# A change to a kernel

A Trainium2 kernel in raw Bass. Each change is traced through the code before it is run; then its result is given, and at the end why.

## The inputs

From the reference program:

~~~python
D_MODEL = 1024
BATCH = 1
SEQ = 512
DEPTH = 1
CHUNK = 64
N_HEADS = 8
HEAD_DIM = 64
D_ATTN = N_HEADS * HEAD_DIM
LEFT_CHUNKS = 8
BAND = (LEFT_CHUNKS + 1) * CHUNK
REL_CLIP = 128
N_REL = 2 * REL_CLIP + 1
D_CONV = D_MODEL // 2
CONV_W = 31
N_BRANCH = 2
D_IN = 2 * D_CONV + 3 * D_ATTN + N_BRANCH * D_MODEL
PEER_HEADS = 8
PEER_NKEYS = 128
PEER_N = PEER_NKEYS * PEER_NKEYS
PEER_DQ = 256
PEER_DH = PEER_DQ // 2
PEER_TOPK = 16
PEER_BLOCK = 128
EPS = 1e-6
NEG_INF = -1e30
kernel_name = 'hybrid_conv_chunkattn_peer_adaln'
_drawn_inputs = setup_inputs
def setup_inputs(seed: int = 0) -> dict:
    key = jax.random.key(seed)
    ks = jax.random.split(key, 24)
    f32 = jnp.float32
    def nrm(k, shape, scale):
        return jax.random.normal(k, shape, f32) * scale
    L, D = DEPTH, D_MODEL
    return {
        'x': nrm(ks[0], (BATCH, SEQ, D), 1.0),
        'c': nrm(ks[1], (BATCH, D), 1.0),
        'w_ada': nrm(ks[2], (L, D, 6 * D), 0.5 * D ** -0.5),
        'b_ada': nrm(ks[3], (L, 6 * D), 0.02),
        'norm1_g': 1.0 + nrm(ks[4], (L, D), 0.1),
        'norm2_g': 1.0 + nrm(ks[5], (L, D), 0.1),
        'w_in': nrm(ks[6], (L, D, D_IN), D ** -0.5),
        'conv_dw': nrm(ks[7], (L, CONV_W, D_CONV), CONV_W ** -0.5),
        'conv_b': nrm(ks[8], (L, D_CONV), 0.02),
        'conv_ln_g': 1.0 + nrm(ks[9], (L, D_CONV), 0.1),
        'conv_ln_b': nrm(ks[10], (L, D_CONV), 0.02),
        'w_conv_out': nrm(ks[11], (L, D_CONV, D), D_CONV ** -0.5),
        'q_norm_g': 1.0 + nrm(ks[12], (L, HEAD_DIM), 0.1),
        'k_norm_g': 1.0 + nrm(ks[13], (L, HEAD_DIM), 0.1),
        'rel_bias': nrm(ks[14], (L, N_HEADS, N_REL), 0.5),
        'w_attn_out': nrm(ks[15], (L, D_ATTN, D), D_ATTN ** -0.5),
        'w_out': nrm(ks[16], (L, D, D), D ** -0.5),
        'peer_wq': nrm(ks[17], (L, D, PEER_HEADS * PEER_DQ), D ** -0.5),
        'peer_keys': nrm(ks[18], (L, PEER_HEADS, 2, PEER_NKEYS, PEER_DH), PEER_DH ** -0.5),
        'peer_u': nrm(ks[19], (L, PEER_N, D), D ** -0.5),
        'peer_v': nrm(ks[20], (L, PEER_N, D), PEER_HEADS ** -0.5),
    }
def setup_inputs(seed=0):
    import zlib
    import numpy as np
    out = dict(_drawn_inputs(seed))
    spreads = {}
    factors = {'b_ada': 4.096,
     'norm1_g': 4.14,
     'norm2_g': 2.697,
     'conv_b': 8.0,
     'conv_ln_g': 4.216,
     'conv_ln_b': 23.077,
     'q_norm_g': 8.0,
     'k_norm_g': 8.0,
     'rel_bias': 4.995}
    for name, (base, spread) in spreads.items():
        noise = np.random.default_rng([zlib.crc32(name.encode()), seed]).standard_normal(out[name].shape)
        drawn = base * np.exp(spread * noise) if base else spread * noise
        out[name] = __import__('jax').numpy.asarray(drawn.astype(out[name].dtype))
    for name, factor in factors.items():
        out[name] = (out[name] * factor).astype(out[name].dtype)
    return out
~~~

## The kernel

This version passes the check below. Parts that the changes do not touch are left out, as marked.

~~~python
from contextlib import ExitStack
import numpy as np
import concourse.bass as bass
from concourse import mybir
ACT = mybir.ActivationFunctionType
ALU = mybir.AluOpType
AX = mybir.AxisListType
F32 = mybir.dt.float32
F32R = mybir.dt.float32r
U32 = mybir.dt.uint32
BF16 = mybir.dt.bfloat16
F16 = mybir.dt.float16
P = 128
T = 512
D = 1024
DC = D // P
# ... lines 17 to 25 left out
NKEY = 128
# ... lines 27 to 35 left out
PAR_COLS = _at
GLU0, QK0, V0, MIX0 = 0, 8, 16, 20
GATES_FIRST = 5
MIX = []
# ... lines 40 to 50 left out
TB = 32
# ... lines 52 to 56 left out
ND = T - P
# ... lines 58 to 95 left out
ADA = 6 * DC
ADA_FIRST = 2 * DC
SH_ROW = 4
QUAD = 4
ADA_ORDER = (8, 4, 9, 10, 5, 11, 6, 12, 7, 13, 14, 15)
assert sorted(ADA_ORDER) == list(range(SH_ROW, ADA_FIRST))
# ... lines 102 to 108 stand in the diff
            return ctx.enter_context(nc.sbuf_tensor("sb_" + name, shape, dt))
        def sem(name):
            return ctx.enter_context(nc.semaphore(name))
        w_hi = sb("w_hi", [P, RING, 1024], F32R)
# ... lines 113 to 120 left out
        par = sb("par", [P, PAR_COLS])
        const = sb("const", [P, 5 * P])
        ones = sb("ones", [P, P])[:, :]
        htok = sb("htok", [P, D])
# ... lines 125 to 127 left out
        scr = sb("scr", [P, 13952])
# ... lines 129 to 133 left out
        def col(name, i=0, n=1):
            return par[:, COL[name][0] + i:COL[name][0] + i + n]
        def at(off, shape):
            n = int(np.prod(shape))
            v = scr[:, off:off + n]
# ... lines 139 to 152 left out
        cond2 = at(6272, [1024])
        pt = at(r1, [2, TT, T])
        gate = at(r1, [DC, T])
        sq = at(11392, [2, T])
        rstd = at(12416, [T])
        cond = at(0, [1024])
# ... lines 159 to 164 stand in the diff
            return at(11392 + h % 2 * (TT * (TT + 1) // 2 * P) + q * (q + 1) // 2 * P, [(q + 1) * P])
        tmp = at(12928, [2, T])
        scores = at(0, [TT, 2 * PH, NKEY])
        keys = at(8192, [2 * PH, NKEY])
# ... lines 169 to 181 left out
        rank_eq = scr[:, 8192:8192 + 1024].bitcast(BF16)
        rank_of = scr[:, 9216:9216 + 1024].bitcast(BF16)
        ident16 = scr[:, 13056:13056 + P // 2].bitcast(BF16)
# ... lines 185 to 195 left out
        bw = scr[:, 11392:11392 + P * PARTS].bitcast(F16).rearrange("p (s n m t) -> p s n m t", s=2, m=PARTS, t=HB)
        ijb = scr[:, 10240:10624].bitcast(F16).rearrange("p (n m t) -> p n m t", m=2, t=HB)
# ... lines 198 to 228 left out
        bank = [ctx.enter_context(nc.psum_tensor(f"bank{b}", [P, 512], F32)) for b in range(8)]
# ... lines 230 to 233 left out
        UB = bank[4:8]
        par_in = sem("par_in")
        ones_ok = sem("ones_ok")
        x_in = [sem(f"x_in{i}") for i in range(2)]
        selt_in = sem("selt_in")
# ... lines 239 to 244 stand in the diff
        dg_ok = sem("dg_ok")
        nb_ok = sem("nb_ok")
# ... lines 247 to 253 stand in the diff
        old_in = [sem(f"old_in{i}") for i in range(2)]
        new_in = [sem(f"new_in{i}") for i in range(2)]
        at_in = [sem(f"at_in{i}") for i in range(2)]
        a_out = [sem(f"a_out{i}") for i in range(2)]
        gw_out = [sem(f"gw_out{i}") for i in range(2)]
        out_in = [sem(f"out_in{i}") for i in range(2)]
        w_round = sem("w_round")
# ... lines 261 to 266 stand in the diff
        sq_ok = sem("sq_ok")
        sa_ok = sem("sa_ok")
        sq_used = sem("sq_used")
        ms_ok = sem("ms_ok")
        rt_early = sem("rt_early")
        rt_ok = sem("rt_ok")
        a_pre = sem("a_pre")
# ... lines 274 to 331 left out
        def sums_read(n):
            if n < QK0:
                return (sig_ok if n % 2 == 0 else u_ok), n // 2 + 1
            if n < V0:
                return sq_ok, DC + n - QK0 + 1
            if n < MIX0:
                return v_ok, n - V0 + 1
            if n < WOUT0:
                kind = MIX[n - MIX0]
                return (m_ok, kind[1] + 1) if kind[0] == "out" else (sig_ok, CC + 2 * kind[1] + kind[2] + 1)
# ... lines 342 to 344 left out
        def _(sp):
            for i in range(2):
                half = slice(i * DC // 2, (i + 1) * DC // 2)
                sp.dma_start(x[:, half, :], x_d[half].rearrange("c p t -> p c t")).then_inc(x_in[i], 16)
            def load(n, slot, src):
                if not isinstance(n, int) or n >= RING:
                    sp.wait_ge(w_split, n - RING + 1)
                return sp.dma_start(stage[:, slot, :], src.rearrange("a p n -> p (a n)"))
            def sh_load(k):
                sp.dma_start(sh_w[:, k, :], w_sh[k]).then_inc(sh_in[k], 16)
            def ada_load(n):
                if n >= 4:
                    sp.wait_ge(ada_used, n - 3)
# ... lines 358 to 374 stand in the diff
            for n in range(3, ADA_FIRST - SH_ROW):
                ada_load(n)
            with sp.Fori(1, FRONT // RING) as turn:
                for slot in range(RING):
                    load(turn * RING + slot, slot, w_front[bass.ds(turn * RING + slot, 1)]).then_inc(w_in[slot], 16)
            with sp.Fori(0, G_FIRST // RING) as turn:
                for slot in range(RING):
                    load(turn * RING + (FRONT + slot), slot, u_d[bass.ds(turn * RING + slot, 1)]).then_inc(w_in[slot], 16)
            def gate_write(part):
                sp.wait_ge(g_cp, (part + 1) * (TB // 4))
                sp.dma_start(g_d[:, :, part:part + 1, :].rearrange("a p n m -> p a (n m)"),
                             gb[:, part % 2, :, :].rearrange("p (a b) t -> p a (b t)", b=4)).then_inc(gw_out[part % 2], 16)
            for q in range(G_FIRST, EARLY):
                load(FRONT + q, q % RING, u_d[q:q + 1]).then_inc(w_in[q % RING], 16)
# ... lines 389 to 391 left out
            load(FUSED, FUSED % RING, u_d[EARLY:EARLY + 1]).then_inc(w_in[FUSED % RING], 16)
            def tile_free(lap, first):
                if not first:
                    sp.wait_ge(c_mul, lap * (2 * LAP) - 2 * LAP)
            def old_g(lap, s, first=False):
                tile_free(lap, first)
                sp.dma_start(tiles[s][0], g_d[bass.ds(lap, 1)].rearrange("a p n m -> p (a n m)")).then_inc(old_in[s], 16)
            def new_g(lap, s, first=False):
                tile_free(lap, first)
                sp.dma_start(tiles[s][1], g_d[bass.ds(lap + EARLY // LAP, 1)].rearrange("a p n m -> p (a n m)")
                             ).then_inc(new_in[s], 16)
            def old_a(lap, s, first=False):
                tile_free(lap, first)
                for i in range(2):
                    sp.wait_ge(a_out[i], lap * (16 * LAP // 2) + 16 * LAP // 2)
                sp.dma_start(a_old[s], a_d[bass.ds(lap * LAP, LAP)].rearrange("a p t -> p a t")).then_inc(at_in[s], 16)
            def lap_loads(lap, s, first=False, last=False):
# ... lines 409 to 411 left out
                for k in range(LAP):
                    unit_load(3 * k, v_d[bass.ds(lap * LAP + k, 1)])
# ... lines 414 to 416 left out
                    if not (last and k == LAP - 1):
                        unit_load(3 * k + 1, u_d[bass.ds(lap * LAP + (EARLY + 1 + k), 1)])
                    if first and k == 0:
                        for i in range(2):
                            sp.wait_ge(gw_out[i], 16 * ND // TB // 2)
# ... lines 422 to 426 left out
                    if k == 1 and last:
                        sp.wait_ge(c_mul, 2 * LAP * (LAPS - 1))
                        sp.wait_ge(x2_out, 16)
                        sp.dma_start(xend, x2_d.rearrange("c p t -> p c t")).then_inc(x2_in, 16)
                    unit_load(3 * k + (1 if last and k == LAP - 1 else 2), v_d[bass.ds(lap * LAP + (EARLY + k), 1)])
            lap_loads(0, 0, first=True)
            with sp.Fori(0, LAPS // 2 - 1) as j:
# ... lines 434 to 436 left out
            for m in range(DC):
                sp.wait_ge(fin_ok, m + 1)
                sp.dma_start(out_d[m], xend[:, m, :]).then_inc(out_in[m % 2], 16)
            for i in range(2):
# ... lines 441 to 446 stand in the diff
                if h in (2, 3):
                    pool.wait_ge(qkn_ok, DC)
                elif h >= 4:
                    pool.wait_ge(sb_ok, PAIR * (h // 2 - 1))
                pool.dma_start(toeps[h % 4], toep_d[:, h, :]).then_inc(toep_in[h % 2], 16)
# ... lines 452 to 457 stand in the diff
                pool.dma_start(ada2[:, n % 2, :], w_ada[n - SH_ROW]).then_inc(ada2_in[n % 2], 16)
            pool.wait_ge(m_ok, DC)
            pool.dma_start(keys[:, :, :], keys_d).then_inc(keys_in, 16)
            def split_unit(n, slot):
                pool.wait_ge(w_round, n + 1)
                if isinstance(n, int):
                    pool.wait_ge(w_split, n)
                else:
                    pool.nop(nofuse=True)
                nc.gpsimd.tensor_tensor(w_lo[:, slot, :], stage[:, slot, :], w_hi[:, slot, :].bitcast(F32),
                                        ALU.subtract).then_inc(w_split, 1)
            for n in range(POOL_FIRST, WQ0 + 4):
                split_unit(n, n % RING)
            pool.wait_ge(a_pre, 2 * DC)
            pool.dma_start(x2_d.rearrange("c p t -> p c t"), x[:, :, :]).then_inc(x2_out, 16)
            with pool.Fori(WQ0 // RING + 1, POOL_LAST // RING) as turn:
                for slot in range(RING):
                    split_unit(turn * RING + slot, slot)
            pool.wait_ge(x2_out, 16)
            pool.wait_ge(idx_ok, 1)
            v_rows_d = v_d.rearrange("j i d -> (j i) d")
            def gather(slot, which, k):
                pool.indirect_dma_start(row(slot), None, v_rows_d if which else u_rows_d,
# ... lines 481 to 500 left out
        def round_unit(act, n, slot):
            act.wait_ge(w_in[slot], 16 * (n // RING + 1) if isinstance(n, int) else n[1])
            nn = n if isinstance(n, int) else n[0]
            if not isinstance(n, int) or n >= RING:
                act.wait_ge(w_used, nn - RING + 1)
# ... lines 506 to 514 stand in the diff
                if used > 0:
                    act.wait_ge(sq_used, used)
                nc.scalar.activation(sq[:, squares % 2, :], src, ACT.Square).then_inc(sq_ok, 1)
                squares += 1
            def norm_square(m, k):
                if m >= 2:
                    act.wait_ge(sa_ok, k * (DC - 2) + max(m - 2, 1))
                square(x[:, m, :], squares - 1 if m < 2 else 0)
            for m in range(DC):
# ... lines 524 to 531 stand in the diff
                act.wait_ge(ms_ok, n)
# ... lines 533 to 543 stand in the diff
                act.wait_ge(n_pre, done + m + 1)
                nc.scalar.activation(wide[:, m, :], wide[:, m, :], ACT.Identity, scale=scale, bias=shift
                                     ).then_inc(a_pre, 1)
                act.wait_ge(a_pre, done + m + 1)
                nc.scalar.activation(act_hi[:, m, :], wide[:, m, :], ACT.Copy).then_inc(a_hi, 1)
                hi += 1
            for m in range(DC):
                act.wait_ge(mod_ok, m + 1)
# ... lines 552 to 558 stand in the diff
                act.wait_ge(w_used, n + 1)
                if n < QK0:
                    if n % 2 == 0:
                        i = n // 2
                        if i >= 2:
                            act.wait_ge(u_ok, i - 1)
                        nc.scalar.activation(tmp[:, i % 2, :], pb, ACT.Sigmoid).then_inc(sig_ok, 1)
                elif n < V0:
                    nc.scalar.activation(wide[:, n - QK0, :], pb, ACT.Copy).then_inc(qk_ok, 1)
                    square(pb, squares - 1)
            for n in range(V0 + 1):
                if n >= 1:
                    evac(n - 1)
# ... lines 572 to 577 stand in the diff
                else:
                    act.wait_ge(w_used, MIX0)
                nc.scalar.activation(vtok[:, tt, :], UB[tt][:, :], ACT.Copy).then_inc(v_ok, 1)
            for s in range(HEADS * TT + LAG + 1):
# ... lines 582 to 586 left out
                if s in AHEAD:
                    round_unit(act, MIX0 + AHEAD.index(s), (MIX0 + AHEAD.index(s)) % RING)
                r = s - LAG
                if 0 <= r < HEADS * TT:
# ... lines 591 to 595 left out
                    nc.scalar.activation(pt[:, h % 2, 0:q + 1, q * P:(q + 1) * P],
                                         UB[r % 2][:, 0:n].rearrange("p (b q) -> p b q", q=P),
                                         ACT.Copy).then_inc(pt_ok, 1)
                if r in [PAIR * k + BEHIND - 2 for k in range(1, TT)]:
                    pair = r // PAIR - 1
                    act.wait_ge(o_ok, PAIR * (pair + 1))
                    nc.scalar.activation(mix_hi[:, CC + pair, :], UB[2 + pair % 2][:, :], ACT.Copy).then_inc(a_hi, 1)
                    hi += 1
# ... lines 604 to 612 stand in the diff
                    _, m, br = kind
                    act.wait_ge(w_used, n + 1)
                    nc.scalar.activation(gate[:, m, :] if br else wide[:, m, :], UB[n % 4][:, :], ACT.Sigmoid).then_inc(sig_ok, 1)
            for n in range(MIX0, WOUT0):
# ... lines 617 to 621 left out
                round_unit(act, n + 3, (n + 3) % RING)
# ... lines 623 to 626 left out
                if n == Y_OUT - 2:
                    for i in range(CC):
                        act.wait_ge(y_nrm, i + 1)
                        nc.scalar.activation(y[:, i, :], y[:, i, :], ACT.Silu, scale=col("ln_g", i),
# ... lines 631 to 643 left out
            for n in range(WOUT0, WQ0):
# ... lines 645 to 648 left out
                round_unit(act, n + 3, (n + 3) % RING)
            nc.scalar.activation(small[:, 43:44], ones[:, 0:1], ACT.Sqrt).then_inc(rt_early, 1)
# ... lines 651 to 653 left out
            for m in range(DC):
                norm_chunk(m, DC, small[:, 16 + m:17 + m], mod[:, 3 * DC + m:3 * DC + m + 1])
                if m in (5, DC - 1):
                    half = int(m == DC - 1)
                    act.wait_ge(ht_ok, 4 * half + 4)
                    nc.scalar.activation(htok[:, half * 512:half * 512 + 512], XB[half][:, :], ACT.Copy).then_inc(ht_cp, 1)
            def wq_evac(c):
# ... lines 661 to 664 left out
                nc.scalar.activation(qf[:, c % 2, :], UB[n % 4][:, :], ACT.Copy).then_inc(qf_ok, 1)
# ... lines 666 to 669 left out
            for c in range(2 * PH):
                if c >= 1:
                    wq_evac(c - 1)
                round_unit(act, WQ0 + c + 3, (WQ0 + c + 3) % RING)
# ... lines 674 to 678 left out
            nc.scalar.activation(rank_of.rearrange("p (r c) -> p r c", c=P),
                                 iota16.rearrange("p (r o) -> p r o", o=1).to_broadcast([P, TOPK, P]),
                                 ACT.Copy).then_inc(ro_ok, 1)
            def slab(t, per, b, first=False):
                q = t * per + b
                if not first:
# ... lines 685 to 688 left out
                    nc.scalar.activation(ga[:, k % 2, :], UB[k][:, 0:ND], ACT.Gelu).then_inc(ge_ok, 1)
                turns = t * (per // 4) + (FRONT // RING + 1 + (b + 3) // 4)
                round_unit(act, (q + (FRONT + 3), turns * 16), (b + 3) % RING)
                if not first:
                    act.wait_ge(ge_ok, q)
                    src, dst = ga[:, k % 2, :], a_d[bass.ds(q - 1, 1)].rearrange("a p t -> p (a t)")
                    act.dma_start(dst, src).then_inc(a_out[k % 2], 16)
            def list_copies(tt, pos):
                act.wait_ge(ijt_ok, tt + 1)
                for c in range(3):
                    src = UB[pos][:, c * P:(c + 1) * P]
# ... lines 700 to 733 left out
            def gelu_new(q, par, unit):
                act.wait_ge(w_used, unit + 1)
                nc.scalar.activation(ga[:, par, :], bank[6 + par][:, 0:ND], ACT.Gelu).then_inc(ge_ok, 1)
            def gelu_dots(lap, par):
                act.wait_ge(row_used, lap_used(lap) + (2 * PICKS_LAP - 2))
                nc.scalar.activation(g3[:, bass.ds(lap * PICKS_LAP + EARLY_DOTS, PICKS_LAP)], dot8[:, par, :], ACT.Gelu
# ... lines 740 to 745 left out
            def lap_ops(j, off, dots=True, last=False):
# ... lines 747 to 749 left out
                def round_at(c):
                    if not (last and c > 3 * LAP - 2):
                        round_unit(act, (unit(c), lap * (16 * 3 * LAP // RING) + 16 * ((STEP0 + c) // RING + 1)), (STEP0 + c) % RING)
# ... lines 753 to 774 left out
            for half in range(2):
                for tt in (0, 2):
                    act.wait_ge(o_sum, half * DT + tt + 1)
                    nc.scalar.activation(oend[:, tt, half * 512:half * 512 + 512], bank[half * DT + tt][:, :],
                                         ACT.Copy).then_inc(o_cp[half], 1)
        @block.vector
        def _(dve):
# ... lines 782 to 790 left out
            def split_unit(n, slot):
                dve.wait_ge(w_round, n + 1)
                nc.vector.tensor_tensor(w_lo[:, slot, :], stage[:, slot, :], w_hi[:, slot, :].bitcast(F32),
                                        ALU.subtract).then_inc(w_split, 1)
# ... lines 795 to 799 left out
                lo += 1
            def ada_unit(n, src, by, arrived, value):
                dve.wait_ge(arrived, value)
                nc.vector.tensor_tensor_reduce(src, src, by, 1.0, 0.0, ALU.mult, ALU.add,
# ... lines 804 to 810 stand in the diff
            def ada_first(c):
                n = ADA_ORDER.index(c)
                ada_unit(c, ada[:, n % 4, :], cond, ada_in[n % 4], 16 * (n // 4 + 1))
            def add_squares(m, k):
# ... lines 815 to 822 left out
            dve.wait_ge(par_in, 32)
            link(nc.vector.tensor_scalar(small[:, 40:41], col("qg"), HD ** -0.5, None, ALU.mult))
            link(nc.vector.tensor_scalar(small[:, 48:48 + DC], col("b_ada", DC, DC), 1.0, None, ALU.add))
            def norm_scale(width):
                count["ms"] = count.get("ms", 0) + 1
# ... lines 828 to 834 stand in the diff
                                        ).then_inc(ms_ok, 1)
                dve.wait_ge(rt_ok, count["ms"])
                link(nc.vector.reciprocal(small[:, 36:36 + TT], small[:, 32:32 + TT]))
# ... lines 838 to 844 stand in the diff
                ada_first(DC + m)
                dve.wait_ge(ada_used, ADA_ORDER.index(DC + m) + 1)
                nc.vector.scalar_tensor_tensor(out=small[:, 8 + m:9 + m], in0=mod[:, DC + m:DC + m + 1],
                                               scalar=small[:, 48 + m:49 + m], in1=col("g1", m),
                                               op0=ALU.add, op1=ALU.mult).then_inc(mod_ok, 1)
            def shift_col(m):
# ... lines 851 to 875 stand in the diff
                for k in range(first, min(first + n, CC * TAPS)):
                    pair, k2 = divmod(k, 2 * TAPS)
                    w, i = k2 // 2, 2 * pair + k2 % 2
                    src, wt = u[:, i, w:w + T], col("dw", i * TAPS + w)
                    if w == 0:
                        dve.wait_ge(u_ok, i + 1)
                        dve.wait_ge(msk_ok, 1)
                        ins = nc.vector.tensor_scalar(y[:, i, :], src, wt, col("conv_b", i), ALU.mult, ALU.add)
                    else:
                        dve.wait_ge(tap_ok, k - 1)
                        ins = nc.vector.scalar_tensor_tensor(out=y[:, i, :], in0=src, scalar=wt, in1=y[:, i, :],
                                                             op0=ALU.mult, op1=ALU.add)
                    ins.then_inc(tap_ok, 1)
                return first + n
            done = 0
            for n in range(MIX0):
                if QUAD - 2 <= n <= V0:
                    split_unit(n + 2, (n + 2) % RING)
                if n == V0:
                    split_unit(n + 3, (n + 3) % RING)
                j = n - 1
                if 0 <= j < QK0 and j % 2 == 1:
                    i = j // 2
                    dve.wait_ge(w_used, j + 1)
                    dve.wait_ge(sig_ok, i + 1)
# ... lines 901 to 907 stand in the diff
                                            ).then_inc(ms_ok, 1)
                    dve.wait_ge(rt_ok, 2)
                    nc.vector.reciprocal(rstd[0:16, :], rstd[0:16, :]).then_inc(ms_ok, 1)
                if n > V0:
                    for m in range((n - V0 - 1) * 3, min((n - V0) * 3, 8)):
                        dve.wait_ge(rb_ok, m + 1)
                        dve.wait_ge(qk_ok, m + 1)
                        nc.vector.scalar_tensor_tensor(out=wide[:, m, :], in0=wide[:, m, :],
# ... lines 916 to 924 stand in the diff
                nc.vector.tensor_tensor(mix_lo[:, CC + pair, :], UB[2 + pair % 2][:, :],
                                        mix_hi[:, CC + pair, :].bitcast(F32), ALU.subtract).then_inc(a_lo, 1)
                lo += 1
            for s in range(HEADS * TT + 4):
# ... lines 929 to 951 left out
            def merge(m):
                n = MIX0 + MIX.index(("out", m))
                dve.wait_ge(w_used, n + 1)
                dve.wait_ge(sig_ok, CC + 2 * m + 2)
                a = mark(nc.vector.tensor_tensor(wide[:, m, :], wide[:, m, :], UB[n % 4][:, :], ALU.mult))
                b = mark(nc.vector.tensor_tensor(gate[:, m, :], gate[:, m, :], XB[m % 2][:, :], ALU.mult))
                dve.wait_ge(step, b)
# ... lines 959 to 964 stand in the diff
                done = conv(done, 6)
            dve.wait_ge(tap_ok, CC * TAPS)
            nc.vector.memset(small[:, 60:61], 0.0).then_inc(conv_ok, 1)
            dve.wait_ge(y_sum, 1)
# ... lines 969 to 971 left out
            split_unit(Y_SUM + 3, (Y_SUM + 3) % RING)
# ... lines 973 to 976 left out
            for n in range(Y_SQ + 3, Y_OUT + 1):
                split_unit(n, n % RING)
            for i in range(CC):
                lo_part(mix_lo[:, i, :], y[:, i, :], mix_hi[:, i, :])
            split_unit(Y_OUT + 1, (Y_OUT + 1) % RING)
            ada_at = ADA_FIRST
            for n in range(Y_OUT, WOUT0):
                split_unit(n + 2, (n + 2) % RING)
# ... lines 985 to 997 left out
            dve.wait_ge(ada_used, n1 - SH_ROW)
# ... lines 999 to 1002 left out
            for n in range(WOUT0, WQ0 + 1):
                if n < WQ0:
                    split_unit(n + 2, (n + 2) % RING)
                    ada_rest(ADA_FIRST + n - MIX0)
                m = n - 1 - WOUT0
                if m >= 0:
                    dve.wait_ge(w_used, n)
                    nc.vector.scalar_tensor_tensor(out=x[:, m, :], in0=UB[(n - 1) % 4][:, :],
                                                   scalar=mod[:, 2 * DC + m:2 * DC + m + 1], in1=x[:, m, :],
                                                   op0=ALU.mult, op1=ALU.add).then_inc(x2_ok, 1)
                if m >= 2:
                    add_squares(m - 1, 1)
# ... lines 1015 to 1021 stand in the diff
                if m >= 2:
                    lo_part(act_lo[:, m - 2, :], wide[:, m - 2, :], act_hi[:, m - 2, :])
            def first_level(tt, h):
                if h == 0 and tt == 0:
                    dve.wait_ge(a_lo, lo)
# ... lines 1027 to 1046 left out
            def topk_pair(units):
                last = {}
                for u_, (tt, h) in enumerate(units):
                    chains = first_level(tt, h)
                    dve.wait_ge(step, max(chains.values()))
                    for a0, na, nb, off in CAND:
                        a = sv[:, tt, 2 * h, a0:a0 + na].rearrange("p (k o) -> p k o", o=1).to_broadcast([P, na, nb])
                        b = sv[:, tt, 2 * h + 1, 0:nb].rearrange("p (o k) -> p o k", o=1).to_broadcast([P, na, nb])
# ... lines 1055 to 1072 left out
            def below_top(tt):
                link(nc.vector.tensor_copy(small[:, 80 + PH * tt:80 + PH * tt + PH], top[:, tt, :, 0]))
                nc.vector.tensor_tensor(top[:, tt, :, :], top[:, tt, :, :],
                                        small[:, 80 + PH * tt:80 + PH * tt + PH].rearrange(
                                            "p (h o) -> p h o", o=1).to_broadcast([P, PH, TOPK]), ALU.subtract
                                        ).then_inc(tk_ok, 1)
            def indices(tt, piece):
# ... lines 1080 to 1102 left out
                if part < 2 and rest == 2:
                    link(nc.vector.tensor_tensor(rank_eq.rearrange("p (r c) -> p r c", c=P),
                                                 rank[:, part:part + 1, :].to_broadcast([P, TOPK, P]),
# ... lines 1106 to 1108 left out
                    link(nc.vector.tensor_tensor(by_head, by_head, six.to_broadcast([P, TOPK, TOPK, PH]), ALU.mult))
# ... lines 1110 to 1119 left out
                if part == 2:
# ... lines 1121 to 1124 left out
                    nc.vector.tensor_tensor(ijw[tt % 2][:, 2, :].rearrange("p (k h) -> p h k", h=PH), e,
                                            small[:, 72:80].rearrange("p (h o) -> p h o", o=1).to_broadcast(
# ... lines 1127 to 1148 left out
            for piece in range(7):
                if piece % 2 == 0:
                    split_unit(POOL_LAST + piece // 2, (POOL_LAST + piece // 2) % RING)
# ... lines 1152 to 1159 left out
            link(nc.vector.tensor_copy(iota2, iota.rearrange("p (o i b) -> p o i b", o=1, b=1).to_broadcast([P, 1, P, 2])))
            def hot_batch(it, n, first):
# ... lines 1162 to 1166 left out
                nc.vector.tensor_tensor(hot_ij[s].rearrange("p c a i b -> p (c a) i b"), iota2.to_broadcast([P, HB, P, 2]),
                                        numbers.to_broadcast([P, HB, P, 2]), ALU.is_equal).then_inc(i2_ok, 1)
                dve.wait_ge(i2_ok, it * TURN_BATCHES + (n + 1))
                hot_j = hot_ij[s][:, 1:2, :, :, :].to_broadcast([P, PARTS, HB // 2, P, 2])
                nc.vector.tensor_tensor(hot_w[:, s, :, :, :, :], hot_j,
                                        parts.rearrange("p (m a) o b -> p m a o b", m=PARTS).to_broadcast([P, PARTS, HB // 2, P, 2]), ALU.mult
# ... lines 1173 to 1205 left out
            def g_turn(it, first):
                weight_parts(it)
                for b in range(G_UNITS):
                    split_unit(it * G_UNITS + (FRONT + G_FIRST + b + 2), (FRONT + G_FIRST + b + 2) % RING)
# ... lines 1210 to 1213 left out
            for n in (4, 5):
                split_unit(POOL_LAST + n, (POOL_LAST + n) % RING)
            for it in range(G_TURNS):
                g_turn(it, it == 0)
            for b in range(EARLY - G_LAST):
                split_unit(FRONT + G_LAST + b + 2, (FRONT + G_LAST + b + 2) % RING)
# ... lines 1220 to 1222 left out
            split_unit(FUSED + 2, (FUSED + 2) % RING)
            old_product(0, 0, 1, 0, 0)
            c_low(0, 0)
            def lap_ops(j, off, dots=True, last=False):
                lap, s = j * 2 + off, off % 2
                turns, turns1 = j + (off // 2 + 1), j + ((off + 1) // 2 + 1)
                def split_at(c):
                    if not (last and c > 3 * LAP - 2):
                        split_unit(lap * (3 * LAP) + (STEP0 + c), (STEP0 + c) % RING)
# ... lines 1232 to 1276 left out
            for half in range(2):
                dve.wait_ge(o_sum, half * DT + 2)
                nc.vector.tensor_copy(oend[:, 1, half * 512:half * 512 + 512], bank[half * DT + 1][:, :]).then_inc(o_cp[half], 1)
                if half == 0:
                    dve.wait_ge(x2_in, 16)
                for m in range(half * DC // 2, (half + 1) * DC // 2):
# ... lines 1283 to 1287 left out
        def _(pe):
            sums = 0
            def sum_squares(m, n, lhs=None, out=None):
                nonlocal sums
                pe.wait_ge(sq_ok, sums + 1)
                nc.tensor.matmul(STAT[:, :] if out is None else out, ones if lhs is None else lhs,
# ... lines 1294 to 1305 left out
            def unit(n, squares={}):
# ... lines 1307 to 1309 left out
                product(UB[n % 4][:, :], n % RING, range(DC), act_hi, act_lo, squares=squares).then_inc(w_used, 1)
            def chunk(n, width, dc, first_lo):
                pe.wait_ge(a_lo, first_lo + dc + 1)
                w = slice(dc * P, (dc + 1) * P)
                for j in range(n, n + width):
# ... lines 1315 to 1318 left out
                    out = UB[j % 4][:, :]
# ... lines 1320 to 1324 left out
            def norm_sums(k):
                nonlocal sums
                pe.wait_ge(sa_ok, (k + 1) * (DC - 2))
                for tt in range(TT):
                    nc.tensor.matmul(STAT[:, tt:tt + 1], sqsum[k][:, tt * P:(tt + 1) * P], ones[:, 0:1], start=True, stop=True)
                sums += DC
                pe.wait_ge(sq_ok, sums)
                for tt in range(TT):
                    last = nc.tensor.matmul(STAT[:, TT + tt:TT + tt + 1], sq[:, 1, tt * P:(tt + 1) * P], ones[:, 0:1],
                                            start=True, stop=True)
                last.then_inc(sq_used, DC)
            def norm_spread(k):
                for tt in range(TT):
                    pe.wait_ge(dg_ok, k * TT + tt + 1)
                    last = nc.tensor.matmul(STAT[:, tt * P:(tt + 1) * P], ones, rstd[:, tt * P:(tt + 1) * P],
                                            start=True, stop=True)
                last.then_inc(nb_ok, 1)
            def shift_rows(k):
                pe.wait_ge(sh_in[k], 16)
                last = nc.tensor.matmul(SHR[0:1, 0:SH_ROW * P], cond_col[:, k:k + 1], sh_w[:, k, :],
                                        start=(k == 0), stop=(k == DC - 1))
                if k == DC - 1:
                    last.then_inc(sh_sum, 1)
            def keep_warm(n, k):
# ... lines 1349 to 1359 stand in the diff
            pe.wait_ge(par_in, 32)
            keep_warm(1, 0)
            pe.wait_ge(sh_cp, 1)
            for m in range(SH_ROW):
                last = nc.tensor.matmul(SHC[:, m:m + 1], sh_row[:, m * P:(m + 1) * P], ones[0:1, 0:1], start=True, stop=True)
            last.then_inc(shm_ok, 1)
            keep_warm(3, 0)
            for dc in range(DC):
                chunk(0, QUAD, dc, 0)
            for n in range(QUAD, V0):
# ... lines 1370 to 1374 left out
            pe.wait_ge(par_in, 32)
# ... lines 1376 to 1384 left out
            for tt in range(TT):
                pe.wait_ge(*sums_read(V0 - 4 + tt))
                t = slice(tt * P, (tt + 1) * P)
                for dc in range(DC):
                    w = slice(dc * P, (dc + 1) * P)
                    nc.tensor.matmul(UB[tt][:, :], act_hi[:, dc, t], w_hi[:, :, w], start=(dc == 0), stop=False)
                    nc.tensor.matmul(UB[tt][:, :], act_hi[:, dc, t], w_lo[:, :, w], start=False, stop=False)
                    last = nc.tensor.matmul(UB[tt][:, :], act_lo[:, dc, t], w_hi[:, :, w], start=False,
# ... lines 1393 to 1412 left out
            def turned(r):
# ... lines 1414 to 1418 left out
                for b in range(att(r)[1] + 1):
                    last = nc.tensor.transpose(UB[r % 2][:, b * P:(b + 1) * P], sc(r)[:, b * P:(b + 1) * P], ident)
                last.then_inc(t_ok, 1)
            def outputs(r):
# ... lines 1423 to 1427 left out
                for kb in range(q + 1):
                    for h2 in range(2):
                        head = slice((2 * pair + h2) * HD, (2 * pair + h2 + 1) * HD)
                        last = nc.tensor.matmul(UB[2 + pair % 2][HD * h2:HD * h2 + HD, t], vtok[:, kb, head],
# ... lines 1432 to 1443 left out
            def mix_unit(n):
                kind = MIX[n - MIX0]
                if kind[0] == "gate":
# ... lines 1447 to 1450 left out
                m = kind[1]
# ... lines 1452 to 1457 left out
                product(UB[n % 4][:, :], n % RING, range(CC), mix_hi, mix_lo)
# ... lines 1459 to 1462 left out
            for i in range(CC):
                last = nc.tensor.matmul(XB[0][:, :], ones, y[:, i, :], start=(i == 0), stop=(i == CC - 1))
# ... lines 1465 to 1503 left out
            def slab(t, per, b):
# ... lines 1505 to 1510 left out
                product(UB[b % 4][:, 0:ND], b % RING, range(DC), act_hi[:, :, 0:ND], act_lo[:, :, 0:ND]
# ... lines 1512 to 1514 left out
            def lists(tt, q):
                pe.wait_ge(ijw_ok, tt + 1)
                pe.wait_ge(ge_ok, q - 1)
                for c in range(2):
                    for r in range(TOPK // 2):
                        nc.tensor.matmul(UB[(q + 2) % 4][:, c * P:(c + 1) * P], eights[:, c, r, :], ident16,
                                         start=(r == 0), stop=(r == TOPK // 2 - 1))
                nc.tensor.transpose(UB[(q + 2) % 4][:, 2 * P:3 * P], ijw[tt % 2][:, 2, :], ident).then_inc(ijt_ok, 1)
# ... lines 1523 to 1556 left out
            def new_slab(n, slot, par, gelus):
                pe.wait_ge(w_split, n + 1)
                pe.wait_ge(ge_ok, gelus)
                product(bank[6 + par][:, 0:ND], slot, range(DC), act_hi[:, :, 0:ND], act_lo[:, :, 0:ND]).then_inc(w_used, 1)
            def v_half(slot, c, half, first=False, final=False):
                w = slice(half * 512, half * 512 + 512)
                for tt in range(DT):
                    out, t = bank[half * DT + tt][:, :], slice(tt * P, (tt + 1) * P)
# ... lines 1565 to 1614 left out
def layouts(i):
# ... lines 1616 to 1628 left out
    for kind in MIX:
        order.append(w_in[20 + DC * kind[2] + kind[1]] if kind[0] == "gate" else w_mix[kind[1]])
    order += list(units(w["w_out"][0])) + list(units(w["peer_wq"][0]))
    w_ada = w["w_ada"][0].T.reshape(ADA, P, D)
    dw = w["conv_dw"][0].reshape(TAPS, CC, P).transpose(2, 1, 0).reshape(P, CC * TAPS)
    par = np.concatenate([cols(w["b_ada"][0]), cols(w["norm1_g"][0]), cols(w["norm2_g"][0]), dw,
# ... lines 1635 to 1651 left out
    u = w["peer_u"][0].reshape(NKEY, NKEY, DC, P).transpose(1, 3, 2, 0).reshape(NKEY, P, D)
    v = w["peer_v"][0].reshape(NKEY, NKEY, D).transpose(1, 0, 2)
    return {
        "w_front": f(np.stack(order)), "w_sh": f(w["w_ada"][0][:, :SH_ROW * P].reshape(P, DC, SH_ROW * P).transpose(1, 0, 2)),
        "w_ada": f(w_ada[list(ADA_ORDER) + list(range(ADA_FIRST, ADA))]), "c": f(w["c"]), "par": f(par), "const": const,
# ... lines 1657 to 1659 left out
def kernel(**inputs):
    import concourse.bacc as bacc
    from concourse.bass_utils import run_bass_kernel_spmd
    arrays = layouts(inputs)
    nc = bacc.Bacc("TRN2", target_bir_lowering=False, num_devices=1)
    aps = [nc.dram_tensor(f"{k}_dram", a.shape, F32, kind="ExternalInput").ap() for k, a in arrays.items()]
    g_d = nc.dram_tensor("g_scratch", (NKEY // 4, P, ND // TB, 4 * TB), F32, kind="Internal").ap()
# ... lines 1667 to 1672 stand in the diff
~~~

## The check

Each version is built for the chip and then run in the instruction-level simulator with its race detector on. The run must end, and the outputs must be finite and agree with the reference within bounds. A version can fail by a data race, a semaphore race, a deadlock, NaN or inf, wrong values, a read of memory that it has not written, or a refusal by the build. The simulator fills memory that was never written with NaN and refuses most reads of bytes that still belong to an earlier tile.

## Change 1, to the kernel above

~~~diff
--- before.py
+++ after.py
@@ -102,7 +102,7 @@
 def att(s):
     pair, r = divmod(s, PAIR)
     return 2 * pair + r % 2, r // 2
-def block_program(nc, w_front, w_sh, w_ada, c_d, par_d, const_d, selt_d, x_d, toep_d, keys_d, u_d, v_d, u_rows_d, g_d, a_d, x2_d, out_d):
+def block_program(nc, w_front, w_sh, w_ada, c_d, par_d, const_d, selt_d, x_d, toep_d, keys_d, u_d, v_d, u_rows_d, g_d, a_d, x2_d, cond_d, out_d):
     ctx = ExitStack()
     with ctx:
         def sb(name, shape, dt=F32):
@@ -159,6 +159,7 @@
         sqsum = (at(1024, [T]), at(10240, [T]))
         sh_w = at(2176, [DC, SH_ROW * P])
         sh_row = scr[0:1, 1536:1536 + SH_ROW * P]
+        cond_row = scr[0:1, 12928:12928 + D]
         cond_col = small[:, 24:24 + DC]
         def sc(s):
             h, q = att(s)
@@ -239,6 +240,8 @@
         sh_in = [sem(f"sh_in{i}") for i in range(DC)]
         condc_in = sem("condc_in")
         condc_ok = sem("condc_ok")
+        condr_in = sem("condr_in")
+        condb_ok = sem("condb_ok")
         sh_sum = sem("sh_sum")
         sh_cp = sem("sh_cp")
         shm_ok = sem("shm_ok")
@@ -247,7 +250,6 @@
         shc_ok = sem("shc_ok")
         ada_in = [sem(f"ada_in{i}") for i in range(4)]
         ada2_in = [sem(f"ada2_in{i}") for i in range(2)]
-        cond_in = sem("cond_in")
         w_in = [sem(f"w_in{i}") for i in range(RING)]
         toep_in = [sem(f"toep_in{i}") for i in range(2)]
         keys_in = sem("keys_in")
@@ -261,6 +263,8 @@
         w_split = sem("w_split")
         w_used = sem("w_used")
         cond_ok = sem("cond_ok")
+        cond_out = sem("cond_out")
+        cond2_in = sem("cond2_in")
         ada_used = sem("ada_used")
         mod_ok = sem("mod_ok")
         n_pre = sem("n_pre")
@@ -358,17 +362,16 @@
                 sp.dma_start(ada[:, n % 4, :], w_ada[n]).then_inc(ada_in[n % 4], 16)
             def front_load(n):
                 load(n, n, w_front[n:n + 1]).then_inc(w_in[n], 16)
+            ada_load(0)
             sh_load(0)
             sh_load(1)
             sp.dma_start(const[:, :], const_d).then_inc(par_in, 16)
-            sp.dma_start(cond, c_d.to_broadcast([P, D])).then_inc(cond_in, 16)
+            sp.dma_start(par[:, :], par_d).then_inc(par_in, 16)
+            ada_load(1)
             for k in range(2, DC):
                 sh_load(k)
-            sp.dma_start(par[:, :], par_d).then_inc(par_in, 16)
-            ada_load(0)
             front_load(0)
             front_load(1)
-            ada_load(1)
             ada_load(2)
             front_load(2)
             front_load(3)
@@ -441,6 +444,8 @@
                 sp.wait_ge(out_in[i], 16 * DC // 2)
         @block.gpsimd
         def _(pool):
+            pool.wait_ge(cond_ok, 2)
+            pool.dma_start(cond_d, cond[0:1, :]).then_inc(cond_out, 16)
             pool.wait_ge(sh_cp, 1)
             nc.gpsimd.memset(u[:, :, 0:TAPS - 1], 0.0).then_inc(msk_ok, 1)
             for h in range(HEADS):
@@ -452,6 +457,8 @@
                 pool.wait_ge(toep_in[h % 2], 16 * (h // 2 + 1))
                 nc.gpsimd.memset(toeps[h % 4][0:CHUNK, T - CHUNK:T], MASKED).then_inc(msk_ok, 1)
             pool.wait_ge(o_ok, HEADS * TT)
+            pool.wait_ge(cond_out, 16)
+            pool.dma_start(cond2, cond_d.to_broadcast([P, D])).then_inc(cond2_in, 16)
             for n in range(ADA_FIRST, ADA):
                 if n >= ADA_FIRST + 2:
                     pool.wait_ge(ada_used, n - 1 - SH_ROW)
@@ -506,9 +513,13 @@
             nc.scalar.activation(w_hi[:, slot, :], stage[:, slot, :], ACT.Copy).then_inc(w_round, 1)
         @block.scalar
         def _(act):
+            act.dma_start(cond_row, c_d).then_inc(condr_in, 16)
             act.dma_start(cond_col, c_d.rearrange("o (p k) -> (o p) k", k=DC)).then_inc(condc_in, 16)
             act.wait_ge(condc_in, 16)
             nc.scalar.activation(cond_col, cond_col, ACT.Silu).then_inc(condc_ok, 1)
+            act.wait_ge(condb_ok, 2)
+            for half in range(2):
+                nc.scalar.activation(cond[:, half * 512:half * 512 + 512], UB[half][:, :], ACT.Silu).then_inc(cond_ok, 1)
             squares = 0
             def square(src, used):
                 nonlocal squares
@@ -524,8 +535,6 @@
                 if m % (DC // 2) == 0:
                     act.wait_ge(x_in[m // (DC // 2)], 16)
                 norm_square(m, 0)
-            act.wait_ge(cond_in, 16)
-            nc.scalar.activation(cond, cond, ACT.Silu).then_inc(cond_ok, 1)
             act.wait_ge(ones_ok, 2)
             nc.scalar.activation(small[:, 42:43], ones[:, 0:1], ACT.Sqrt).then_inc(rt_early, 1)
             def token_roots(n):
@@ -533,11 +542,9 @@
                 nc.scalar.activation(small[:, 32:32 + TT], small[:, 32:32 + TT], ACT.Sqrt, scale=1.0 / D, bias=small[:, 41:42]
                                      ).then_inc(rt_ok, 1)
             token_roots(1)
-            for n in range(2):
-                round_unit(act, n, n)
             act.wait_ge(sh_sum, 1)
             nc.scalar.activation(sh_row, SHR[0:1, 0:SH_ROW * P], ACT.Copy).then_inc(sh_cp, 1)
-            round_unit(act, 2, 2)
+            round_unit(act, 0, 0)
             hi = 0
             def norm_chunk(m, done, scale, shift):
                 nonlocal hi
@@ -552,7 +559,8 @@
                 act.wait_ge(shc_ok, m + 1)
                 norm_chunk(m, 0, small[:, 8 + m:9 + m], mod[:, m:m + 1])
                 if m == 0:
-                    round_unit(act, QUAD - 1, QUAD - 1)
+                    for n in range(1, QUAD):
+                        round_unit(act, n, n)
                     act.dma_start(selt, selt_d).then_inc(selt_in, 16)
             def evac(n):
                 pb = UB[n % 4][:, :]
@@ -572,6 +580,7 @@
                     round_unit(act, n + 3, (n + 3) % RING)
             act.wait_ge(ms_ok, 2)
             nc.scalar.activation(rstd[0:16, :], rstd[0:16, :], ACT.Sqrt).then_inc(rt_ok, 1)
+            act.wait_ge(cond_out, 16)
             for tt in range(TT):
                 if tt < TT - 1:
                     act.wait_ge(v_sum, tt + 1)
@@ -604,9 +613,6 @@
             act.wait_ge(o_ok, HEADS * TT)
             nc.scalar.activation(mix_hi[:, CC + 3, :], UB[3][:, :], ACT.Copy).then_inc(a_hi, 1)
             hi += 1
-            act.dma_start(cond2, c_d.to_broadcast([P, D])).then_inc(cond_in, 16)
-            act.wait_ge(cond_in, 32)
-            nc.scalar.activation(cond2, cond2, ACT.Silu).then_inc(cond_ok, 1)
             def mix_evac(n):
                 kind = MIX[n - MIX0]
                 if kind[0] == "gate":
@@ -804,7 +810,7 @@
                                                mod[:, n:n + 1]).then_inc(ada_used, 1)
             def ada_rest(n):
                 if n == ADA_FIRST:
-                    dve.wait_ge(cond_ok, 2)
+                    dve.wait_ge(cond2_in, 16)
                 ada_unit(n, ada2[:, n % 2, :], cond2, ada2_in[n % 2], 16 * ((n - ADA_FIRST) // 2 + 1))
             nc.vector.memset(ones, 1.0).then_inc(ones_ok, 1)
             nc.vector.memset(small[:, 41:42], EPS).then_inc(ones_ok, 1)
@@ -828,7 +834,7 @@
                 nc.vector.tensor_scalar(rstd, STAT[:, :], 1.0 / width, EPS, ALU.mult, ALU.add).then_inc(ms_ok, 1)
                 dve.wait_ge(rt_ok, count["ms"])
                 link(nc.vector.reciprocal(rstd, rstd))
-            def token_inverse(k):
+            def token_scale(k):
                 count["ms"] = count.get("ms", 0) + 1
                 dve.wait_ge(sq_used, DC + k * (2 * DC + CC))
                 nc.vector.tensor_reduce(small[:, 32:32 + TT], STAT[:, 0:2 * TT].rearrange("p (a t) -> p t a", a=2), AX.X, ALU.add
@@ -838,7 +844,6 @@
                 for tt in range(TT):
                     nc.vector.tensor_scalar(rstd[:, tt * P:(tt + 1) * P], ident, small[:, 36 + tt:37 + tt], None, ALU.mult
                                             ).then_inc(dg_ok, 1)
-                dve.wait_ge(nb_ok, k + 1)
             def normal(m):
                 nc.vector.tensor_tensor(wide[:, m, :], x[:, m, :], STAT[:, :], ALU.mult).then_inc(n_pre, 1)
             def scale_col(m):
@@ -851,25 +856,26 @@
                 ada_first(m)
                 dve.wait_ge(ada_used, ADA_ORDER.index(m) + 1)
                 nc.vector.tensor_tensor(mod[:, m:m + 1], mod[:, m:m + 1], col("b_ada", m), ALU.add).then_inc(shc_ok, 1)
-            dve.wait_ge(cond_ok, 1)
+            dve.wait_ge(cond_ok, 2)
             scale_col(0)
-            token_inverse(0)
+            token_scale(0)
+            shift_col(SH_ROW)
+            dve.wait_ge(nb_ok, 1)
             normal(0)
-            split_unit(0, 0)
-            split_unit(1, 1)
             normal(1)
             dve.wait_ge(shm_ok, 1)
             nc.vector.tensor_tensor(mod[:, 0:SH_ROW], SHC[:, 0:SH_ROW], col("b_ada", 0, SH_ROW), ALU.add).then_inc(shc_ok, SH_ROW)
-            shift_col(SH_ROW)
+            split_unit(0, 0)
+            scale_col(1)
             for m in range(DC):
                 if 0 < m < DC - 1:
                     normal(m + 1)
-                if m < DC - 1:
+                if 0 < m < DC - 1:
                     scale_col(m + 1)
                 lo_part(act_lo[:, m, :], wide[:, m, :], act_hi[:, m, :])
                 if m == 0:
-                    split_unit(2, 2)
-                    split_unit(3, 3)
+                    for n in range(1, QUAD):
+                        split_unit(n, n)
                 elif SH_ROW + m < DC:
                     shift_col(SH_ROW + m)
             def conv(first, n):
@@ -901,7 +907,7 @@
                     nc.vector.tensor_tensor(u[:, i, TAPS - 1:], tmp[:, i % 2, :], UB[j % 4][:, :],
                                             ALU.mult).then_inc(u_ok, 1)
                 if n == V0:
-                    done = conv(done, 8)
+                    done = conv(done, 4)
                     dve.wait_ge(sq_used, 2 * DC)
                     count["ms"] += 1
                     nc.vector.tensor_scalar(rstd[0:16, :], STAT[0:16, :], 1.0 / HD, EPS, ALU.mult, ALU.add
@@ -916,9 +922,9 @@
                                                        scalar=small[:, 40:41] if m < 4 else col("kg"),
                                                        in1=XB[m % 2][:, :], op0=ALU.mult, op1=ALU.mult
                                                        ).then_inc(qkn_ok, 1)
-                        done = conv(done, 2)
+                        done = conv(done, (4, 3, 2, 3, 3, 2, 3, 2)[m])
                 if 4 <= n <= V0:
-                    done = conv(done, 6 if n < V0 else 5)
+                    done = conv(done, 6 if n < V0 else 3)
             def o_lo(pair):
                 nonlocal lo
                 dve.wait_ge(a_hi, lo + 1)
@@ -959,6 +965,7 @@
                 nc.vector.tensor_tensor(wide[:, m, :], wide[:, m, :], gate[:, m, :], ALU.add).then_inc(m_ok, 1)
             for n in range(MIX0, MIX0 + len(AHEAD)):
                 split_unit(n, n % RING)
+            done = conv(done, 4)
             o_lo(3)
             for n in range(MIX0, Y_SUM):
                 split_unit(n + 3, (n + 3) % RING)
@@ -1015,7 +1022,8 @@
             dve.wait_ge(ada_used, ADA - SH_ROW)
             link(nc.vector.tensor_tensor(mod[:, n1:ADA], mod[:, n1:ADA], col("b_ada", n1, ADA - n1), ALU.add))
             dve.wait_ge(step, count["step"])
-            token_inverse(1)
+            token_scale(1)
+            dve.wait_ge(nb_ok, 2)
             for m in range(DC + 2):
                 if m < DC:
                     normal(m)
@@ -1349,11 +1357,15 @@
                 src = mix_hi[:, 0, :] if k else x[:, 0, :]
                 for _ in range(n):
                     nc.tensor.matmul(IDLE[k][:, :], mix_hi[:, 0, 0:P] if k else ident, src, start=True, stop=True)
+            pe.wait_ge(ones_ok, 1)
+            pe.wait_ge(condr_in, 16)
+            for half in range(2):
+                nc.tensor.matmul(UB[half][:, :], ones[0:1, :], cond_row[:, half * 512:half * 512 + 512], start=True, stop=True
+                                 ).then_inc(condb_ok, 1)
             pe.wait_ge(condc_ok, 1)
             for k in range(DC):
                 shift_rows(k)
-                if k == 3:
-                    pe.wait_ge(ones_ok, 1)
+                if k == 1:
                     norm_sums(0)
                 if k == 4:
                     norm_spread(0)
@@ -1667,6 +1679,7 @@
     a_d = nc.dram_tensor("a_scratch", (EARLY, P, ND), F32, kind="Internal").ap()
     x2_d = nc.dram_tensor("x2_scratch", (DC, P, T), F32, kind="Internal").ap()
     out_d = nc.dram_tensor("out_dram", (DC, P, T), F32, kind="ExternalOutput").ap()
-    block_program(nc, *aps, g_d, a_d, x2_d, out_d)
+    cond_d = nc.dram_tensor("cond_scratch", (1, D), F32, kind="Internal").ap()
+    block_program(nc, *aps, g_d, a_d, x2_d, cond_d, out_d)
     r = run_bass_kernel_spmd(nc, [{f"{k}_dram": a for k, a in arrays.items()}], core_ids=[0])
     return np.ascontiguousarray(r.results[0]["out_dram"].reshape(1, D, T).transpose(0, 2, 1))
~~~

### Trace

1. Hunks in order.
- Signature: adds `cond_d`, a DRAM scratch of shape (1, 1024).
- `cond_row = scr[0:1, 12928:12928 + D]`: new view, partition 0, columns 12928 to 13951.
- Semaphores: adds `condr_in`, `condb_ok`, `cond_out`, `cond2_in`; removes `cond_in`.
- SP queue: reorders `ada_load`, `sh_load` and `par`; drops the broadcast load of `cond`.
- Pool: stores `cond[0:1, :]` to `cond_d`, and later loads `cond2` from it.
- Scalar start: loads `cond_row`; after `condb_ok` 2, Silu from `UB[0]` and `UB[1]` into the halves of `cond`. The old Silu is removed.
- Scalar: `round_unit(0)` alone follows the `sh_row` copy; units 1 to 3 follow chunk 0.
- Scalar: waits `cond_out` before the `vtok` copies; loses its `cond2` load and Silu.
- Vector: `ada_rest` waits `cond2_in`; `token_inverse` becomes `token_scale` without the `nb_ok` wait; startup order changes; convolution counts change.
- PE: two K=1 matmuls into `UB[0]` and `UB[1]`; `norm_sums(0)` moves to k == 1.
- Host: creates `cond_d`.

2. `cond_row` bounds and sharing. 12928 + 1024 = 13952, exactly the width of `scr`. `tmp = at(12928, [2, T])` covers the same bytes. Could `tmp` be written too early? Its first printed write is the Sigmoid in `evac(0)` on Scalar, after that engine's `act.wait_ge(condb_ok, 2)`, so both PE reads are over.

3. New matmuls. Both operands are F32 on partition 0, the output is [128, 512] F32, one bank each. `pe.wait_ge(ones_ok, 1)` covers the `ones` memset and `pe.wait_ge(condr_in, 16)` covers the load. Each matmul raises `condb_ok`, and Scalar waits for 2. Legal and ordered.

4. Next writers of those banks. `chunk(0, ...)` writes `UB[0]` only after `a_lo`, which rests on Scalar's later work. `shift_rows(0)` and `(1)` run before `norm_sums(0)` and write `SHR`; its bank is among the left-out lines, so nothing is concluded about it. From `norm_sums(0)` on, `sq_ok` 8 places PE after the Silu reads.

5. Does Scalar's early wait deadlock? `condb_ok` needs `ones_ok` from Vector's first memset and `condr_in` from Scalar's own first DMA. PE then stops in `norm_sums(0)` for `sa_ok` 6 and `sq_ok` 8, fed by Scalar's squares after the Silu. No cycle in the printed lines.

6. `cond` and its store. Pool waits `cond_ok` 2, raised once per half by Scalar. Pool later waits `cond_out` 16 before reading `cond_d` into `cond2`, so the DRAM write has landed. `ada_rest` waits `cond2_in` 16. The removed second Silu is not missed, since `cond` was stored after Silu.

7. `ada` ring order. `ADA_ORDER` begins 8, 4, 9, 10, 5, 11, 6, 12, 7, 13, 14, 15. Vector now does `scale_col(0)` = 8, `shift_col(4)` = 4, `scale_col(1)` = 9; m=0 adds none; m=1 gives 10, 5; m=2 gives 11, 6; m=3 gives 12, 7; m=4 to 6 give 13, 14, 15. The order matches, so the `ada_used` counts and slots `n % 4` agree.

8. `nb_ok` after the split of `token_scale`. `dve.wait_ge(nb_ok, 1)` stands before `normal(0)`, and `dve.wait_ge(nb_ok, 2)` before the second loop. The wait was moved, not lost.

9. Does moving `shift_col(SH_ROW)` disturb `shc_ok`? Two kinds of line raise it: `shift_col` by 1, and the `SHC` add by `SH_ROW` = 4. Before the change the add came first, giving 4, then `shift_col(4)` gave 5. Now `shift_col(4)` runs before `normal(0)`, so the value goes 0, 1, and only after `dve.wait_ge(shm_ok, 1)` to 5.

10. The reader. Scalar at m=0 runs `act.wait_ge(mod_ok, 1)`, `act.wait_ge(shc_ok, m + 1)`, that is 1, then `norm_chunk(0, ...)` with bias `mod[:, 0:1]`. The 1 comes from column 4, while column 0 is written by the add, `mod[:, 0:SH_ROW] = SHC + b_ada`. So this wait no longer covers the column being read.

11. Does another wait order it? `mod_ok` 1 is from `scale_col(0)`, before the add. Inside `norm_chunk`, `n_pre` 1 is from `normal(0)`, also before it: Vector's order is `shift_col(4)`, `normal(0)`, `normal(1)`, wait `shm_ok`, add. Scalar's earlier `sh_sum` wait precedes its own `sh_row` copy, from which PE goes on to `SHC` and `shm_ok`; that chain runs away from Scalar, not back to it. `round_unit(act, 0, 0)` waits only `w_in[0]`. Nothing closes the gap.

12. Timing. After `sh_cp`, Scalar has a 1024-column copy to do while PE runs `keep_warm(1, 0)`, four small matmuls, and Vector an add. Either side may come first, especially if `w_in[0]` is late. The Vector write and Scalar read of `mod[:, 0:1]` are unordered on any schedule. For m=1 the wait is 2, reached only at 5, so later chunks are covered.

13. Is this a semaphore race rather? All `shc_ok` increments are on Vector in one order, so the count itself is deterministic; it just reaches 1 too soon.

14. Remaining places. `split_unit` runs 0, then 1 to 3, matching Scalar's `round_unit` order; Scalar's chunk 0 does not wait on splits. Convolution counts: at V0 4 + 3 replaces 8 + 5, the eight calls total 22 against 16, and `conv(done, 4)` is added; 33 against 29, capped by `min(..., CC * TAPS)`. The taps end complete.

15. Weighing. The other moves are covered by printed waits, apart from the `SHR` bank that cannot be read. The certain fault is `mod[:, 0:1]`: Scalar's bias read and Vector's add have no order. The detector should report that first; a schedule with Scalar ahead would instead read an unwritten column. Forecast: a data race.

Verdict before the run: it fails with a data race (chance of passing: 5 in 100).

### Result

The version failed with a data race.

~~~text
RaceCondition: Single-core race (core 0)
WRITE(sb_mod) without proper synchronization with prior op READ(sb_mod) which is Activation instruction #18, but this WRITE is only synchronized with Activation instructions through #16.
Prior Instruction I-1851 : ACT Activation wait:S[n_pre]>=1 out=[dt.float32@sb_wide_set:[[4096, 128], [1, 512]]] in=[dt.float32@sb_wide_set:[[4096, 128], [1, 512]], dt.float32@sb_mod_set:[[48, 128], [1, 1]], dt.float32@sb_small_set+8:[[160, 128], [1, 1]], 0] func=ActivationFunctionType.Identity  update:S[a_pre]++1
Current Instruction I-3778 : DVE TensorTensor out=[dt.float32@sb_mod_set:[[48, 128], [1, 4]]] in=[dt.float32@bank2_set:[[512, 128], [1, 4]], dt.float32@sb_par_set:[[202, 128], [1, 4]]] op=AluOpType.add  update:S[shc_ok]+=4
~~~

## Trying a fix

Steps 9 to 11 found it: the DVE `TensorTensor` writing four `sb_mod` columns is the `shc_ok` +4 add, and Activation #18 (I-1851) is chunk 0 reading its bias. Scalar must wait for count 5 in chunks 0 to 4, keeping the early `shift_col(SH_ROW)`.

~~~diff
--- before.py
+++ after.py
@@ -557,5 +557,5 @@
             for m in range(DC):
                 act.wait_ge(mod_ok, m + 1)
-                act.wait_ge(shc_ok, m + 1)
+                act.wait_ge(shc_ok, max(m, SH_ROW) + 1)
                 norm_chunk(m, 0, small[:, 8 + m:9 + m], mod[:, m:m + 1])
                 if m == 0:
~~~

Count 5 is reached only after both `shift_col(4)` and the four-column add, and chunks 5 to 7 keep counts 6 to 8. No deadlock should follow: the add needs `shm_ok`, fed by the `sh_row` copy that Scalar issues earlier, and Vector waits for `round_unit` and chunk 0 only after the add. The remaining risk is a fault hidden by this one, such as `cond2` overlapping a left-out view; a pass is likely. Chance of passing: 84 in 100.

The patched version passed the check.

The run bears out the cause and the patch: with `max(m, SH_ROW) + 1` the race is gone, though the patched version was not run on a chip. The patch cures the fault. It orders chunk 0 after the add whose result it reads, and that order is needed. The waits for m = 1 to 3 rise to 5 as well, but the count never rested between 1 and 5, so nothing is lost and the early `shift_col(SH_ROW)` stays.

## Why change 1 failed

A completion count orders a reader after a write only if every way of reaching it includes that write. In the passing kernel the add over `mod[:, 0:SH_ROW]` raised `shc_ok` first, so any count of 1 or more implied it. The Trainium skill gives the ground: engines synchronise only through semaphores, and unsynchronised access to the same memory is a real hazard. A chip would be harmed whenever Scalar got ahead, taking an unwritten column as the shift (not run).

The trace in hindsight. Steps 9 to 11 decided the case and hold.

Step 12 is false in part: "After `sh_cp`" "PE runs `keep_warm(1, 0)`". That call stands before `pe.wait_ge(sh_cp, 1)`, so only the four `SHC` matmuls stand between that wait and the raise of `shm_ok`.

Step 14's "The taps end complete" rests partly on left-out lines, since the calls whose number is printed give 72 + 33 = 105 of 124; the rest falls to `done = conv(done, 6)` in the later loop and to any call in left-out lines.

Step 4 left the bank of `SHR` open; the patched version leaves those lines alone and passes in the simulator.

The message settles the order that step 12 left open: Scalar read first in the failing run, and the detector reported a race.

To carry over. When an increment is moved on its engine past another increment of the same semaphore, recount which write each waited value now stands for, above all where one write adds several counts at once.
